# A change to a kernel

A Trainium2 kernel in Tile. Each change is traced through the code before it is run; then its result is given, and at the end why.

## The inputs

From the reference program:

~~~python
D_MODEL = 1024
BATCH = 1
SEQ = 512
DEPTH = 1
CHUNK = 64
QBLK = 128
N_MIXERS = 4
N_MEM = 256
ATT_HEADS = 16
ATT_HD = D_MODEL // ATT_HEADS
ML_HEADS = 4
ML_DK = D_MODEL // 2 // ML_HEADS
ML_DV = D_MODEL // ML_HEADS
GLA_HEADS = 4
GLA_DK = D_MODEL // 2 // GLA_HEADS
GLA_DV = D_MODEL // GLA_HEADS
GLA_RANK = 16
GLA_TAU = 16.0
XA_HEADS = 4
XA_HD = D_MODEL // XA_HEADS
D_FF = 2816
CONV_W = 3
DN_ALPHA = (2.0 * DEPTH) ** 0.25
DN_BETA = (8.0 * DEPTH) ** -0.25
LN_EPS = 1e-5
RMS_EPS = 1e-6
FOX_F_BIAS = 2.0
ML_F_BIAS = 3.0
SB_IN = 3 * D_MODEL
FOX_IN = 3 * D_MODEL + ATT_HEADS
ML_WIDTHS = [ML_HEADS * ML_DK, ML_HEADS * ML_DK, ML_HEADS * ML_DV, ML_HEADS * ML_DV, ML_HEADS, ML_HEADS]
GLA_WIDTHS = [GLA_HEADS * GLA_DK, GLA_HEADS * GLA_DK, GLA_HEADS * GLA_DV, GLA_HEADS * GLA_DV, GLA_RANK]
F32 = jnp.float32
HEAD_A = 64
N_HEADS_A = 8
C_A = N_HEADS_A * HEAD_A
R_DECAY = 64
R_ICLR = 64
R_VRES = 32
GN_EPS = HEAD_A * 1e-5
C_B = 512
C_C = 512
N_POOL_GROUPS = 4
def setup_inputs(seed=0):
    out = dict(first_inputs(seed))
    for name, value in second_inputs(seed + 1).items():
        if name != "x":
            out[name + "_2"] = value
    return out
def setup_inputs(seed=0):
    import zlib
    import numpy as np
    out = dict(_drawn_inputs(seed))
    spreads = {}
    factors = {'ffn_conv_b': 4.148,
     'rwkv_w_up_2': 28.766,
     'rwkv_a0_2': 4.333,
     'rwkv_k_k_2': 13.595,
     'rwkv_gn_b_2': 7.606,
     'rwkv_k_a_2': 2.693}
    for name, (base, spread) in spreads.items():
        noise = np.random.default_rng([zlib.crc32(name.encode()), seed]).standard_normal(out[name].shape)
        drawn = base * np.exp(spread * noise) if base else spread * noise
        out[name] = __import__('jax').numpy.asarray(drawn.astype(out[name].dtype))
    for name, factor in factors.items():
        out[name] = (out[name] * factor).astype(out[name].dtype)
    return out
~~~

## The kernel

This version passes the check below. Parts that the changes do not touch are left out, as marked.

~~~python
import math
import functools
from contextlib import ExitStack
import concourse.bass as bass
import concourse.tile as tile
from concourse import mybir
from concourse._compat import with_exitstack
from concourse.masks import make_identity
F32 = mybir.dt.float32
F32R = mybir.dt.float32r
I32 = mybir.dt.int32
AF = mybir.ActivationFunctionType
ALU = mybir.AluOpType
PSUM = bass.MemoryType.PSUM
P = 128
S = 512
D = 1024
KC = D // P
# ... lines 19 to 24 stand in the diff
ALPHA = 2.0 ** 0.25
LN_EPS = 1e-5
RMS_EPS = 1e-6
MAGIC = 0x5F3759DF
COLS = {}
_at = 0
for _n, _w in (("ffw0", 2 * NF), ("ffw1", 2 * NF), ("ffw2", 2 * NF), ("ffb", 2 * NF), ("mu", 17), ("w0", 4), ("a0", 4),
               ("k_k", 4), ("k_a", 4), ("r_k", 4), ("gn_w", 4), ("gn_b", 4), ("cw0", 4), ("cw1", 4), ("cw2", 4),
               ("pool_scale", 4), ("inv", 16)):
    COLS[_n] = _at
    _at += _w
C0 = float(math.exp(-0.5))
GN_EPS = 64e-5
def f32(ap):
    return ap.bitcast(F32)
class Split:
    def __init__(self, hi, lo):
# ... lines 42 to 50 stand in the diff
def model_kernel(ctx: ExitStack, tc: tile.TileContext, a: dict, out: bass.AP, dbg: dict):
    nc = tc.nc
    stop = dbg.get("stop")
    V, G, A, T = nc.vector, nc.gpsimd, nc.scalar, nc.tensor
    ctx.enter_context(tc.manual_schedule())
    const = ctx.enter_context(tc.tile_pool(name="const", bufs=1))
    wp = ctx.enter_context(tc.tile_pool(name="wp", bufs=1))
    big = ctx.enter_context(tc.tile_pool(name="big", bufs=1))
    sm = ctx.enter_context(tc.tile_pool(name="sm", bufs=1))
    psp = ctx.enter_context(tc.tile_pool(name="psp", bufs=1, space=PSUM))
    ALLS = slice(None)
# ... lines 62 to 68 stand in the diff
        return big.tile(shape, dt, tag="B", bufs=5, name=name)
    def big_split(name, shape):
        return Split(bigt(name + "h", shape), bigt(name + "l", shape))
    def sub(s, *idx):
        return Split(s.hi[idx], s.lo[idx])
    units = []
    spare_units = set()
    loaded, conved, taken, ringed, freed = [0], [0], [0], [0], [0]
# ... lines 77 to 80 left out
    def w_load():
        i = loaded[0]
        if i >= len(units) or i >= conved[0] + RAW * len(raw_of):
            return False
        raws[i] = raw_of[i % len(raw_of)]()
        u = units[i]
        nc.sync.dma_start(raws[i] if len(u.shape) == 2 else raws[i].rearrange("p (k m) -> p k m", m=M), u)
        loaded[0] += 1
        return True
    def w_conv():
# ... lines 91 to 106 left out
        A.copy(w.hi, raw)
        lo_of.tensor_tensor(w.lo, raw, f32(w.hi), ALU.subtract)
# ... lines 109 to 111 left out
    def w_take():
        i = taken[0]
        taken[0] += 1
        while i not in ready:
# ... lines 116 to 130 left out
    wait = dict(WAIT, **dbg.get("wait", {}))
# ... lines 132 to 148 left out
    def beside(gen, wait=0):
        back.append([gen, wait])
# ... lines 151 to 164 left out
        T.matmul(ps, l, r, start=start, stop=stop)
# ... lines 166 to 170 left out
    def mm3(ps, pairs, start=True, stop=True, ticks=True):
# ... lines 172 to 181 left out
    def split_to(x, hi, lo, eng=G):
# ... lines 183 to 185 left out
    def gemm_T(ps, w, x, t0=0, t1=S):
        wv = view(w, KC, P)
        mm3(ps, [(sub(wv, ALLS, k), sub(x, ALLS, k, slice(t0, t1))) for k in range(KC)])
    def chunk(x, n=S, tag="g"):
        ps = bank(tag, "ps_chunk")
# ... lines 191 to 193 left out
    def chunks_by_halves(tags, x):
        pss = [bank(t, "ps_lead") for t in tags]
        ws = [w_take() for _ in tags]
        for ps, w in zip(pss, ws):
# ... lines 198 to 204 left out
    def rsqrt(v, eps, fill=()):
        fill = list(fill)
        n = v.shape[1]
        new = lambda name: sm.tile([P, n], F32, tag=f"rs{n}", bufs=12, name=name)
        ve, nv, y, t = new("rs_v"), new("rs_n"), new("rs_y"), new("rs_t")
        V.tensor_scalar(ve, v, eps, None, ALU.add)
        V.tensor_scalar(nv, v, eps, -0.5, ALU.add, ALU.mult)
        V.tensor_scalar(y.bitcast(I32), ve.bitcast(I32), -0.5, float(MAGIC), ALU.mult, ALU.add)
        for _ in range(3):
            if n == 1:
                V.scalar_tensor_tensor(t, y, nv, y, ALU.mult, ALU.mult)
            else:
                V.tensor_tensor(t, y, y, ALU.mult)
                V.tensor_tensor(t, t, nv, ALU.mult)
            if fill:
                fill.pop(0)()
            V.scalar_tensor_tensor(y, t, 1.5, y, ALU.add, ALU.mult)
            if fill:
                fill.pop(0)()
        while fill:
            fill.pop(0)()
        return y
# ... lines 227 to 236 left out
    def rows_units(name, *steps):
        for n, cs in steps:
            for c in cs:
                if n:
                    spare_units.add(len(units))
                units.append(a[name][n, c])
    MEM_AT = 6
    for hp in range(NPAIR):
        if hp == MEM_AT:
            for u in range(2):
                spare_units.add(len(units))
                units.append(a["memT"][4 * u:4 * u + 4].rearrange("k p m -> p k m"))
        qk = [a["w_qk"][hp], a["w_qk"][NPAIR + hp]]
        v = lambda g: [a["w_v"][g, 0], a["w_v"][g, 1]]
        units += qk + v(0) if hp == 0 else qk + v((hp + 1) // 2) if hp % 2 and hp < 7 else qk
    units += [a["w_xk"][c] for c in range(8)]
    rows_units("w_o", (0, range(4)), (1, range(4)))
    units += [a["w_xv"][n, c] for n in range(2) for c in range(4)]
    units += [a["w_xq"][c] for c in range(8)]
    rows_units("w_xo", (0, range(3)), (1, range(3)), (0, [3]), (1, [3]))
    for f0, f1 in parts:
        for c in range(f0, f1):
            if c == KEEP_AT:
                rows_units("w_dn", (1, range(f0 // 2, f1 // 2)))
            units += [a["w_ff"][j] for j in (c, NF + c)]
        if f1 == NF:
            rows_units("w_dn", (0, range(f0 // 2, f1 // 2)))
        else:
            units += [a["w_dn"][n, c] for n in range(2) for c in range(f0 // 2, f1 // 2)]
    units += [a["w_in"][16]]
    units += [a["w_in"][4 * n + p] for p in (0, 1) for n in range(3)]
    units += [a["w_in"][c + i] for i in range(4) for c in (21, 25, 17, 29)]
    merge_units = lambda n: [u for d in range(0, 8, 2)
                             for u in (a["w_in"][41 + 8 * n + d], a["w_br"][n, d // 2], a["w_in"][42 + 8 * n + d])]
    units += merge_units(1)
    units += [a["w_in"][4 * n + p] for p in (2, 3) for n in range(3)]
    units += [a["w_in"][c + i] for i in POOLS for c in (33, 37)]
    units += [a["w_in"][12 + p] for p in range(4)]
    units += merge_units(2)
    units += [a["w_in"][41 + d] for d in range(KC)] + [a["w_br"][0, d] for d in range(4)]
    rows_units("w_out", (1, range(4)), (0, range(4)))
    xT = big_split("xT", [P, KC, S])
    yT = big_split("yT", [P, NPAIR, S])
    x_raw = {}
    at_ctx = ExitStack()
    at = at_ctx.enter_context(tc.tile_pool(name="at", bufs=1))
    def att(tag, bufs, name, shape=None, dt=F32):
        return at.tile(shape or [P, S], dt, tag=tag, bufs=bufs, name=name)
    def load_x(k):
        x_raw[k] = att("w", 5, "xr")
        nc.sync.dma_start(x_raw[k], a["xT"][k])
    def conv_x(k):
        xr = x_raw.pop(k)
        A.copy(xT.hi[:, k], xr)
        V.tensor_tensor(xT.lo[:, k], xr, f32(xT.hi[:, k]), ALU.subtract)
    om = const.tile([P, 17], F32, name="om")
# ... lines 293 to 299 stand in the diff
        V.tensor_scalar(oka, col("k_a", 0, 4), -1.0, 1.0, ALU.mult, ALU.add)
        nc.sync.dma_start(wup[0:64], a["w_up"])
        nc.sync.dma_start(wup[64:128], a["a_up"])
        G.memset(bd1, 0.0)
# ... lines 304 to 315 stand in the diff
    def first_load(c, o):
        nc.sync.dma_start(raw2[c][:, o], units[c][:, o])
    def first_conv(c, o):
        A.copy(first[c].hi[:, o], raw2[c][:, o])
        V.tensor_tensor(first[c].lo[:, o], raw2[c][:, o], f32(first[c].hi[:, o]), ALU.subtract)
    FIRST = [(0, slice(0, 256)), 0, (1, slice(0, 256)), 1, (0, slice(256, 1024)), 2, (1, slice(256, 1024)), 3, 4, 5, 6, 7]
    order = [f for f in FIRST if f not in (5, 6, 7)]
# ... lines 323 to 333 left out
    ready.update(enumerate(first))
    colp = const.tile([P, a["cols"].shape[1]], F32, name="colp")
    nc.sync.dma_start(colp, a["cols"])
    ident = const.tile([P, P], F32, name="ident")
    make_identity(nc, ident)
    masks = at.tile([P, 3, S], F32, name="masks")
    G.memset(masks, 0.0)
    for m, o in [(0, 0), (0, 384), (1, 384), (2, 128), (2, 384)]:
        G.affine_select(out=masks[:, m, o:o + P], in_=masks[:, m, o:o + P], pattern=[[-1, P]],
                        compare_op=ALU.is_gt, fill=1.0, base=0, channel_multiplier=1)
    def qk_tile(name):
        return att("qk", 7, name, dt=F32R)
    k_lo = [at.tile([P, S], F32R, name=f"kl{e}") for e in range(2)]
    for e in range(2):
        A.mul(k_lo[e][hrow(1 - e)], masks[hrow(1 - e), 0], 0.0)
    def gemm_q(ps=None):
        if ps is None:
            ps = chunk(xT)
        q = [qk_tile("q") for _ in range(2)]
        for e in range(2):
            A.copy(q[e][hrow(e)], ps[hrow(e)])
        for e in range(2):
            own = hrow(e)
            V.tensor_tensor(q[e][hrow(1 - e)], ps[own], f32(q[e][own]), ALU.subtract)
        return q
    def gemm_k(ps=None):
# ... lines 360 to 362 left out
        for o in range(2):
            for e in range(2):
                A.copy(k[e].hi[hrow((e + o) % 2)], ps[hrow(e)])
        for e in range(2):
            own = hrow(e)
            V.tensor_tensor(k[e].lo[own], ps[own], f32(k[e].hi[own]), ALU.subtract)
        return k
    vws = []
    def gemm_v(vs, t):
        if not vws:
            vws.extend(view(w_take(), 4, 256) for _ in range(2))
        ps = bank("g", "ps_v", [P, 2, 2, HD])
        mm3(ps.rearrange("p a b d -> p (a b d)"),
            [(sub(xT, ALLS, k, tok(t)), sub(vws[k // 4], ALLS, k % 4)) for k in range(KC)])
# ... lines 377 to 383 left out
    def attention(hp, q, k, vs):
# ... lines 385 to 389 left out
        def weights_of(pss, m):
            keep = att("keep", 2, "keep")
# ... lines 392 to 409 left out
        pss = [bank("a", "ps_s") for _ in range(2)]
# ... lines 411 to 414 left out
        yield wait["at0"]
        for e in range(2):
# ... lines 417 to 421 left out
            yield wait["at0"]
# ... lines 423 to 425 left out
            yield wait["at1"] if e == 0 else wait["at2"]
# ... lines 427 to 440 left out
        yield wait["at3"]
        group([(0, 2, 2), (0, 3, 2), (1, 2, 2), (1, 3, 2)])
        yield wait["at3"]
# ... lines 444 to 446 left out
        yield wait["at4"]
# ... lines 448 to 456 left out
    for hp in range(NPAIR):
# ... lines 458 to 466 left out
        else:
            pss = [bank("g", "ps_chunk") for _ in range(2)]
# ... lines 469 to 482 left out
        beside(attention(hp, q, k, vs[hp // 2]), wait["as"] if hp < NPAIR - 1 else wait["as7"])
# ... lines 484 to 491 left out
        ps = chunk(memT, M)
# ... lines 493 to 512 left out
    def add_residual(ps, t, n, scale=ALPHA):
# ... lines 514 to 517 left out
    def moments(t):
        mv = sm.tile([P, 2], F32, tag="mv", bufs=4, name="mv")
        V.bn_aggr(mv, stats[t])
        return mv
    def layer_norm(pool, t, g, b):
        mv = moments(t)
# ... lines 524 to 528 left out
        for n in range(2):
            cs = slice(512 * n, 512 * n + 512)
            V.scalar_tensor_tensor(half(t, n), tmp[:, cs], rs, b[:, cs], ALU.mult, ALU.add)
    def to_T(src, hT, t, c, diag=None):
        ps = bank("b", "ps_hT", [P, 4, P])
# ... lines 534 to 543 left out
    def gemm_rows(x, finish, room, plan=PLAN, kept=()):
# ... lines 545 to 550 left out
        pss = {}
# ... lines 552 to 588 left out
    def four(name, shape, dt=F32):
        return xa.tile(shape, dt, tag="four", bufs=2, name=name)
# ... lines 591 to 593 left out
    def finish_norm(pool, gb, hT):
        def finish(t, n, ps):
            add_residual(ps, t, n)
            row_stats(t, n)
            if n == 1:
                layer_norm(pool, t, *gb)
                beside(turn(hres[:, t], hT, t), wait["turn"])
        return finish
    def eight(name, shape):
        return xa.tile(shape, F32R, tag="eight", bufs=2, name=name)
# ... lines 604 to 608 left out
    for n in range(2):
        ws = [view(w_take(), 2, 512) for _ in range(4)]
        pss = [bank(t, "ps_v2") for t in ("gg", "gc")[n]]
# ... lines 612 to 625 left out
    def memory_head(h):
        pT = Split(four("pTh", [P, 2, S], F32R), four("pTl", [P, 2, S], F32R))
        prs = []
        for t0 in (0, 2):
# ... lines 630 to 633 left out
            mx, nm, sums, ri = (sm.tile([P, 2], F32, tag=n, bufs=4, name=n) for n in ("mx", "nm", "sums", "ri"))
# ... lines 635 to 671 left out
        ps = chunk(hT)
# ... lines 673 to 702 left out
    dram = ctx.enter_context(tc.tile_pool(name="dram", bufs=1, space=bass.MemoryType.DRAM))
    x2 = dram.tile([NT, P, D], F32, name="x2")
# ... lines 705 to 714 left out
        A.activation(c, ps, AF.Identity, scale=cw(2), bias=col("ffb", j))
# ... lines 716 to 718 left out
    def gated(f, cg, cv):
# ... lines 720 to 722 left out
        yield wait["gl" if end else "gate"]
# ... lines 724 to 732 left out
    for pi, (f0, f1) in enumerate(parts):
        if pi:
            run_ahead(spare_in(bigt("wxh", [P, 8, 512]), bigt("wxl", [P, 8, 512])))
        for f in range(f0, f1):
            if f == KEEP_AT:
                kept = kept_units()
            cs = []
            for isv in range(2):
                ps = lead.pop(0)() if lead else chunk(hT)
                cs.append(conv(f + NF * isv, ps))
            beside(gated(f, *cs))
# ... lines 744 to 747 left out
        def finish_down(t, n, ps):
            add_residual(ps, t, n, None if last else ALPHA)
            if last:
                row_stats(t, n)
                if n == 1:
                    layer_norm(ff, t, ln_g, ln_b)
                    if stop != "x2":
                        beside(second_in(t, *second_norm(t)), wait[f"sn{t}"])
        def second_norm(t):
            nc.sync.dma_start(x2[t], hres[:, t])
            ms = sm.tile([P, 2], F32, tag="ms2", bufs=4, name="ms")
            hp = ff.tile([P, D], F32, tag="hp", bufs=2, name="hp")
            for n in range(2):
                cs = slice(512 * n, 512 * n + 512)
                sq = ff.tile([P, 512], F32, tag="sq", bufs=2, name="sq")
                A.activation(sq, half(t, n), AF.Square, accum_out=ms[:, n:n + 1])
                G.tensor_tensor(hp[:, cs], half(t, n), pre[:, cs], ALU.mult)
            return ms, hp
        def second_in(t, ms, hp):
            ms2 = sm.tile([P, 1], F32, tag="ms", bufs=4, name="ms2")
            V.tensor_scalar(ms2, ms[:, 0:1], ms[:, 1:2], 1.0 / D, ALU.add, ALU.mult)
            nx = rsqrt(ms2, RMS_EPS)
            diag = None
            if t < NT - 1:
                A.mul(hp, hp, nx)
            else:
                diag = ff.tile([P, P], F32, tag="diag", bufs=1, name="diag")
                V.tensor_scalar(diag, ident, nx, None, ALU.mult)
            yield wait[f"st{t}"]
            yield from turn(hp, h3T, t, diag)
# ... lines 778 to 780 left out
        else:
            for n in range(2):
                pss = [bank(t, "ps_d") for t in ("aabb" if n == 0 else "gggc")]
                for f in range(f0, f1):
                    if (f - f0) % 2 == 0:
                        w = view(w_take(), 2, 512)
                    for t in range(NT):
                        mm3(pss[t], [(sub(gated_of(f), ALLS, tok(t)), sub(w, ALLS, (f - f0) % 2))], start=f == f0, stop=f == f1 - 1)
                    if (f - f0) % 2:
                        w_done()
                for t in range(NT):
                    finish_down(t, n, pss[t])
    if stop == "x2":
        dump([hres[:, t] for t in range(NT)])
        ff_ctx.close()
        return
    until(lambda: {0, 1} <= turned)
    hT = h3T()
    lead = chunks_by_halves("ggga", hT)
    until(lambda: len(turned) == NT)
    drain()
    ff_ctx.close()
    b2 = ctx.enter_context(tc.tile_pool(name="b2", bufs=1))
    def slot(name, shape=None, dt=F32):
        return b2.tile(shape or [P, S], dt, tag="p", bufs=19, name=name)
# ... lines 806 to 817 stand in the diff
        ps = proj_in()
        s = make(name)
        A.activation(s, ps, AF.Identity, scale=om[:, j:j + 1])
        V.scalar_tensor_tensor(s[:, 1:S], ps[:, 0:S - 1], col("mu", j), s[:, 1:S], ALU.mult, ALU.add)
        return s
    def silu(x, name, ps=False, make=temp):
        sg = make(name + "_s")
        A.activation(sg, x, AF.Sigmoid)
        (V if ps else G).tensor_tensor(sg, x, sg, ALU.mult)
        return sg
    NB2 = 2
# ... lines 829 to 844 stand in the diff
        for z, (o, b) in enumerate(((sg, "w0"), (ai, "a0"))):
            ps = bank("b", "ps_wa")
            T.matmul(ps, wup[hrow(z), tok(p)], wa[hrow(z)], start=True, stop=True)
            A.activation(o, ps, AF.Sigmoid, bias=col(b, p))
        sq = slot("sq")
        A.activation(sq, k, AF.Square, scale=col("k_k", p))
        cs = slot("cs")
        V.tensor_tensor_scan(cs, reset.rearrange("p c t -> p (c t)"), sg, 0.0, ALU.mult, ALU.add)
        yield wait["p1"]
        ps = bank("b", "ps_ss")
        for t in range(NT):
            T.matmul(ps[:, 2 * t:2 * t + 2], sq[:, tok(t)], bd1[:, :, 0], start=True, stop=True)
        ss = sm.tile([P, 8], F32, tag="ss", bufs=2, name="ss")
        V.tensor_scalar(ss, ps[:, 0:8], 1e-24, None, ALU.max)
        ri = rsqrt(ss, 0.0)
        rb = slot("rb", [P, 8, HD])
        A.copy(rb, ri.unsqueeze(2).to_broadcast([P, 8, HD]))
# ... lines 862 to 870 stand in the diff
        ps = bank("b", "ps_ri")
        for t in range(NT):
            T.transpose(ps[:, tok(t)], rb[:, 2 * t:2 * t + 2].rearrange("p a b -> p (a b)"), ident)
        kk = slot("kk")
        V.scalar_tensor_tensor(kk, k, col("k_k", p), ps, ALU.mult, ALU.mult)
# ... lines 876 to 884 stand in the diff
            T.matmul(ps, bd1r.rearrange("p a b -> p (a b)"), part, start=part is rk.hi, stop=part is rk.lo)
# ... lines 886 to 899 stand in the diff
            for t in range(NT):
# ... lines 901 to 943 stand in the diff
        G.memset(xt.rearrange("p j i -> p (j i)")[:, 0::33], 1.0)
        yield
        lo_ring[0] = G
        for j in range(31):
            n = 31 - j
            tm = b2.tile([64, 256], F32, tag="tm", bufs=1, name="tm")[:, 0:(j + 1) * n].rearrange("p (c i) -> p c i", i=n)
            V.tensor_tensor(tm, ab[:, j:j + 1, j + 1:32].to_broadcast([64, j + 1, n]),
                            xt[:, 0:j + 1, j:j + 1].to_broadcast([64, j + 1, n]), ALU.mult)
            V.tensor_tensor(xt[:, 0:j + 1, j + 1:32], xt[:, 0:j + 1, j + 1:32], tm, ALU.add)
# ... lines 953 to 1058 stand in the diff
        if b:
            yield from together(*[rwkv_out(p) for p in pairs])
    def new_y(name):
        ysplit.clear()
        ycur["t"] = bigt(name, [P, 2, 4, S])
    def y_split(i, x):
        yield wait["ysp"]
        split_to(x, ycur["t"][:, 0, i], ycur["t"][:, 1, i])
        ysplit.add(i)
    def rwkv_out(p):
        o = temp("yo")
        V.scalar_tensor_tensor(o, bvs[p], col("gn_b", p), zss.pop(p), ALU.add, ALU.mult)
        yield wait["yo"]
        ya[p] = split_to(o, slot("yah", dt=F32R), slot("yal", dt=F32R))
    def short_conv(i):
        ps = proj_in()
        cu = temp("cu")
        A.copy(cu, ps)
        ps = proj_in()
        V.tensor_tensor(cu, ps, cu, ALU.mult)
        y = temp("cy")
        A.activation(y, cu, AF.Identity, scale=col("cw2", i))
        for r in (1, 0):
            V.scalar_tensor_tensor(y[:, 2 - r:S], cu[:, 0:S - 2 + r], col(f"cw{r}", i), y[:, 2 - r:S], ALU.mult, ALU.add)
        ps = proj_in()
        V.tensor_tensor(y, ps, y, ALU.mult)
        zs = silu(proj_in(), "cz", ps=True)
        G.tensor_tensor(y, y, zs, ALU.mult)
        beside(y_split(i, y), 1)
    def pool(i, pw):
        x = temp("pu")
        A.copy(x, proj_in())
        pooled = {}
        beside(pool_window(i, x, pooled))
        zs = silu(proj_in(), "pz", ps=True)
        beside(pool_mix(i, pw, pooled, zs), wait["mix"])
    def pool_window(i, x, pooled):
# ... lines 1096 to 1098 left out
        while w < win:
            s2 = temp("ps2")
            G.tensor_tensor(s2[:, w:S], s[:, w:S], s[:, 0:S - w], ALU.add)
            G.tensor_copy(s2[:, 0:w], s[:, 0:w])
            s, w = s2, 2 * w
        yield wait[f"pw{i}"]
        V.scalar_tensor_tensor(s[:, win - 1:S], s[:, win - 1:S], 1.0 / win, x[:, win - 1:S], ALU.mult, ALU.subtract)
        V.tensor_tensor(s[:, 0:win - 1], s[:, 0:win - 1], col("inv", 0, win - 1), ALU.mult)
        V.tensor_tensor(s[:, 0:win - 1], s[:, 0:win - 1], x[:, 0:win - 1], ALU.subtract)
        pooled["h"] = split_to(s, temp("plh", dt=F32R), temp("pll", dt=F32R))
    def pool_mix(i, pw, pooled, zs):
        while not pooled:
            yield
        yield wait["mx"]
        ps = bank("b", "ps_mix")
        mm3(ps, [(sub(pw, ALLS, i), pooled["h"])], ticks=False)
        V.scalar_tensor_tensor(zs, ps, col("pool_scale", i), zs, ALU.mult, ALU.mult)
        yield from y_split(i, zs)
    def gate(g):
        A.activation(g, proj_in(), AF.Sigmoid)
        return g
    def merge(n):
        if "t" not in mT:
            mT["t"] = bigt("merged", [P, KC, S], F32)
        merged = mT["t"]
        y = [sub(Split(ycur["t"][:, 0], ycur["t"][:, 1]), ALLS, i) for i in range(4)] if n else ya
        for d in range(KC):
            g = gate(temp("gate")) if n else gates[:, d]
            if d % 2 == 0:
                w = w_take()
            wv = Split(*[x.rearrange("p (c k n) -> p c k n", c=2, k=4) for x in (w.hi, w.lo)])
            if n:
                until(lambda: len(ysplit) == 4)
            ps = bank("g", "ps_br")
            mm3(ps, [(sub(wv, ALLS, d % 2, k), y[k]) for k in range(4)])
            if d % 2:
                w_done()
            if n == 1:
                V.tensor_tensor(merged[:, d], ps, g, ALU.mult)
            else:
                V.tensor_tensor(g, ps, g, ALU.mult)
                G.tensor_tensor(merged[:, d], merged[:, d], g, ALU.add)
            if n == 0 and d > 1:
                fin(d - 2)
        if n == 0:
            fin(KC - 2)
            fin(KC - 1)
    mT = {}
    ya = [None] * 4
    ps = proj_in()
    A.activation(wa, ps, AF.Identity, scale=om[:, 16:17])
    V.scalar_tensor_tensor(wa[:, 1:S], ps[:, 0:S - 1], col("mu", 16), wa[:, 1:S], ALU.mult, ALU.add)
    A.activation(wa[0:64], wa[0:64], AF.Tanh)
    def rwkv_all():
        for b in range(2):
            yield from rwkv_steps(b)
    def rwkv_in(b):
        for p in (2 * b, 2 * b + 1):
            rkv[p] = tuple(shifted(4 * n + p, "rkv"[n], slot) for n in range(3))
    beside(rwkv_all())
    rwkv_in(0)
    new_y("yb")
    for i in range(4):
        short_conv(i)
    merge(1)
    rwkv_in(1)
    pw_raw = temp("pw_raw", [P, 4, P])
    nc.sync.dma_start(pw_raw, a["pool_w"].rearrange("g c d -> c g d"))
    pw = quad("pw", [P, 2, 4, P], F32R)
    pw = split_to(pw_raw, pw[:, 0], pw[:, 1])
    new_y("yp")
    for i in POOLS:
        pool(i, pw)
    for p in range(4):
        z = shifted(12 + p, "z", temp)
        zss[p] = silu(z, "z", make=slot)
        if p < 2:
            until(lambda: p in normed)
            beside(rwkv_out(p), 2)
    merge(2)
    gates = bigt("gates", [P, KC, S], F32)
    for d in range(KC):
        gate(gates[:, d])
    drain()
    if stop == "ya":
        for p in range(4):
            t = slot("dbg")
            V.tensor_tensor(t, f32(ya[p].hi), f32(ya[p].lo), ALU.add)
            nc.sync.dma_start(out[p], t)
        return
    mg = {}
    def fin(d):
        m = mT["t"][:, d]
        mg[d] = Split(mgh[:, d], slot("mgl", dt=F32R))
        A.copy(mg[d].hi, m)
        V.tensor_tensor(mg[d].lo, m, f32(mg[d].hi), ALU.subtract)
    post = quad("post", [P, D])
    nc.sync.dma_start(post, a["post_w"][0].partition_broadcast(P))
    run_ahead(spare_in(bigt("wxh", [P, 8, 512]), bigt("wxl", [P, 8, 512])))
    raw_of.append(lambda: quad("wr", [P, 1024]))
    mgh = bigt("mgh", [P, KC, S])
    merge(0)
    xr, oh = {}, {}
    def load_xr():
        for t in range(NT):
            xr[t] = [slot("xr") for _ in range(2)]
            for z in range(2):
                nc.sync.dma_start(xr[t][z], x2[t][:, 512 * z:512 * z + 512])
    def finish_out(t, n, ps):
        cs = slice(512 * n, 512 * n + 512)
        if n == 0:
            stats[t] = sm.tile([P, 2, 6], F32, tag="bn", bufs=4, name="bn")
        V.bn_stats(stats[t][:, n], ps)
        if n == 1:
            mv = moments(t)
            ms = sm.tile([P, 1], F32, tag="ms", bufs=4, name="ms")
            V.scalar_tensor_tensor(ms, mv[:, 0:1], mv[:, 0:1], mv[:, 1:2], ALU.mult, ALU.add)
        o = oh[t, n] = temp("oh")
        def scaled(z):
            z = slice(z, z + 512 // (1 + n))
            V.tensor_tensor(o[:, z], ps[:, z], post[:, cs][:, z], ALU.mult)
        if n == 0:
            scaled(0)
            return
        rs = rsqrt(ms, RMS_EPS, [functools.partial(scaled, z) for z in (0, 256)])
        for z in (1, 0):
            cs = slice(512 * z, 512 * z + 512)
            V.scalar_tensor_tensor(xr[t][z], oh[t, z], rs, xr[t][z], ALU.mult, ALU.add)
            nc.sync.dma_start(out[0, tok(t), cs], xr[t][z])
    gemm_rows(lambda k: mg[k], finish_out, (),
              PLAN2[:2] + [load_xr] + PLAN2[2:], kept_units())
def pack(inputs):
# ... lines 1231 to 1233 left out
    def cols(w):
        k, n = w.shape
        return w.reshape(k // P, P, n // P, P).transpose(2, 1, 0, 3).reshape(n // P, P, k)
    def rows(w, n, kc):
        k, m = w.shape
        return w.reshape(k // (P * kc), kc, P, m // n, n).transpose(3, 0, 2, 1, 4).reshape(m // n, k // (P * kc), P, kc * n)
    def tok(x):
        return x.T.reshape(x.shape[1] // P, P, x.shape[0])
# ... lines 1242 to 1260 left out
    inv = np.broadcast_to((1.0 / np.arange(1, 17)).astype(np.float32), (P, 16))
# ... lines 1262 to 1287 left out
~~~

## The check

Each version is built for the chip and then run in the instruction-level simulator with its race detector on. The run must end, and the outputs must be finite and agree with the reference within bounds. A version can fail by a data race, a semaphore race, a deadlock, NaN or inf, wrong values, a read of memory that it has not written, or a refusal by the build. The simulator fills memory that was never written with NaN and refuses most reads of bytes that still belong to an earlier tile. Tile gives a tile its slot at its first write; tiles of one tag take their slots in the order in which the code first writes them, while other ready work may be reordered; a deadlock over slots is found when the kernel is built.

## Change 1, to the kernel above

~~~diff
--- before.py
+++ after.py
@@ -19,6 +19,8 @@
 NT = S // P
 M = 256
 HD = 64
+CH = 64
+NCH = S // CH
 NPAIR = 8
 FF = 2816
 NF = FF // P
@@ -42,9 +44,9 @@
         self.hi, self.lo = hi, lo
 WAIT = {
     "quant": 1550, "turn": 4, "sn0": 1, "sn1": 4, "sn2": 5, "sn3": 3, "st0": 5, "st1": 4, "st2": 5, "st3": 4,
-    "gate": 4, "p1": 2, "p2": 5, "p3": 4, "p4": 3, "ac": 2, "tk": 1, "inv": 1, "invn": 3, "pw0": 4, "pw1": 4,
-    "pw2": 6, "pw3": 7, "mx": 4, "ysp": 1, "gl": 1, "xc": 3, "av": 4, "so0": 1, "so1": 1, "pp": 1, "su": 1,
-    "ss": 1, "sy": 1, "us": 5, "ye": 3, "yo": 3, "yt": 1, "at0": 1, "at1": 1, "at2": 1, "at3": 1, "at4": 1,
+    "gate": 4, "p1": 2, "p2": 5, "p3": 4, "p4": 3, "ac": 2, "tk": 2, "inv": 1, "invn": 3, "pw0": 4, "pw1": 4,
+    "pw2": 6, "pw3": 7, "mx": 4, "ysp": 1, "gl": 1, "xc": 4, "x1": 1, "x2": 2, "x3": 2, "so": 2, "mp": 2, "pp": 1,
+    "ss": 2, "us": 3, "ye": 4, "yo": 3, "yt": 1, "at0": 1, "at1": 1, "at2": 1, "at3": 1, "at4": 1,
     "at5": 2, "mh0": 2, "mh1": 3, "mh2": 1, "mh3": 2, "mh4": 1, "mix": 2, "as7": 2, "qa": 1650, "as": 1,
 }
 @with_exitstack
@@ -62,7 +64,7 @@
     tok = lambda t: slice(t * P, (t + 1) * P)
     rows = lambda c: slice(32 * c, 32 * c + 32)
     hrow = lambda e: slice(HD * e, HD * e + HD)
-    c3 = lambda x: x.rearrange("p (c t) -> p c t", t=32)
+    c3 = lambda x: x.rearrange("p (c t) -> p c t", t=CH)
     def bank(tag, name, shape=None):
         return psp.tile(shape or [P, S], F32, tag=tag, bufs={"g": 3, "a": 2, "b": 2, "c": 1}[tag], name=name)
     def bigt(name, shape, dt=F32R):
@@ -293,7 +295,6 @@
     oka = const.tile([P, 4], F32, name="oka")
     bd1 = const.tile([P, 2, HD], F32, name="bd1")
     bd1r = const.tile([P, 2, HD], F32R, name="bd1r")
-    tri = const.tile([P, 2, 32], F32, name="tri")
     wup = const.tile([P, 512], F32, name="wup")
     def small_constants():
         V.tensor_scalar(om, col("mu", 0, 17), -1.0, 1.0, ALU.mult, ALU.add)
@@ -304,12 +305,6 @@
         for e in range(2):
             G.memset(bd1[hrow(e), e], 1.0)
         G.tensor_copy(bd1r, bd1)
-        G.memset(tri, 1.0)
-        for c in range(4):
-            for z in range(2):
-                v = tri[rows(c), z]
-                G.affine_select(out=v, in_=v, pattern=[[1, 32]], compare_op=ALU.is_gt if z == 0 else ALU.is_ge,
-                                fill=0.0, base=0, channel_multiplier=-1)
     raw2 = [wp.tile([P, 1024], F32, tag="wr", bufs=RAW, name="wr") for _ in range(2)]
     first = [Split(wp.tile([P, 1024], F32R, tag="wh", bufs=CONV, name="wh"),
                    wp.tile([P, 1024], F32R, tag="wl", bufs=CONV, name="wl")) for _ in range(2)]
@@ -806,12 +801,21 @@
     def temp(name, shape=None, dt=F32):
         return b2.tile(shape or [P, S], dt, tag="e", bufs=6, name=name)
     def double(name):
-        return b2.tile([P, 16, 2, 32], F32, tag="d", bufs=2, name=name)
+        return b2.tile([P, NT, 4, CH], F32, tag="d", bufs=2, name=name)
     def quad(name, shape, dt=F32):
         return b2.tile(shape, dt, tag="q4", bufs=3, name=name)
-    reset = b2.tile([P, 16, 32], F32, name="reset")
+    reset = b2.tile([P, NCH, CH], F32, name="reset")
     G.memset(reset, 1.0)
     G.memset(reset[:, :, 0:1], 0.0)
+    tri = b2.tile([P, 2, CH], F32, name="tri")
+    id64 = b2.tile([P, CH], F32, name="id64")
+    G.memset(tri, 1.0)
+    for e in range(2):
+        for z in range(2):
+            v = tri[hrow(e), z]
+            G.affine_select(out=v, in_=v, pattern=[[1, CH]], compare_op=ALU.is_gt if z == 0 else ALU.is_ge,
+                            fill=0.0, base=0, channel_multiplier=-1)
+        G.tensor_copy(id64[hrow(e)], ident[hrow(e), hrow(e)])
     def proj_in():
         return lead.pop(0)() if lead else chunk(hT)
     def shifted(j, name, make):
@@ -829,16 +833,14 @@
     misc = bigt("misc", [P, 16, 2, P], F32)
     ar = misc[:, 0:8].rearrange("p (q z h) e d -> p q z (h e d)", q=2, z=2)
     vu = misc[:, 8:16]
-    states = b2.tile([P, 3, NB2, P], F32, name="states")
-    st, dk = [states[:, z] for z in range(2)], states[:, 2]
     wa = b2.tile([P, S], F32, name="wa")
-    pc = b2.tile([P, NB2, 16, 1], F32, name="pc")
+    pc = b2.tile([P, NB2, NCH, 1], F32, name="pc")
     rkv, bvs, keep = {}, {}, {}
     ycur, zss, ysplit, normed = {}, {}, set(), set()
-    kr = lambda c: slice(64 * (c % 2), 64 * (c % 2) + 32)
-    br = lambda c: slice(64 * (c % 2) + 32, 64 * (c % 2) + 64)
-    kbr = lambda c: slice(64 * (c % 2), 64 * (c % 2) + 64)
-    def rwkv_pair(p, ab, abd):
+    kr = lambda h: slice(CH * h, CH * h + CH)
+    ur = lambda h: slice(CH * (1 - h), CH * (1 - h) + CH)
+    sts = ar[:, :, 0].rearrange("p q (g d) -> p q g d", d=CH)
+    def rwkv_pair(p, ab, abd, a21):
         r, k, v = rkv.pop(p)
         q = p % NB2
         sg, ai = slot("sg"), slot("ai")
@@ -862,9 +864,9 @@
         km = slot("km")
         A.activation(km, ai, AF.Identity, scale=col("k_a", p), bias=oka[:, p:p + 1])
         G.tensor_tensor(km, k, km, ALU.mult)
-        dec = b2.tile([P, 16, 33], F32, tag="dec", bufs=1, name="dec")
+        dec = b2.tile([P, NCH, CH + 1], F32, tag="dec", bufs=1, name="dec")
         G.memset(dec[:, :, 0:1], 1.0)
-        A.activation(dec[:, :, 1:33], c3(cs), AF.Exp, scale=-C0)
+        A.activation(dec[:, :, 1:CH + 1], c3(cs), AF.Exp, scale=-C0)
         inv = slot("inv")
         A.activation(inv, cs, AF.Exp, scale=C0)
         yield wait["p2"]
@@ -876,9 +878,9 @@
         rk = slot("rk")
         V.scalar_tensor_tensor(rk, r, col("r_k", p), km, ALU.mult, ALU.mult)
         rk = split_to(rk, slot("rkh", dt=F32R), slot("rkl", dt=F32R), V)
-        G.tensor_copy(pc[:, q], dec[:, :, 32:33])
-        V.tensor_tensor(c3(ar[:, q, 0]), c3(kk), dec[:, :, 0:32], ALU.mult)
-        G.tensor_tensor(c3(ar[:, q, 1]), c3(r), dec[:, :, 1:33], ALU.mult)
+        G.tensor_copy(pc[:, q], dec[:, :, CH:CH + 1])
+        V.tensor_tensor(c3(ar[:, q, 0]), c3(kk), dec[:, :, 0:CH], ALU.mult)
+        G.tensor_tensor(c3(ar[:, q, 1]), c3(r), dec[:, :, 1:CH + 1], ALU.mult)
         yield wait["p3"]
         ps = bank("b", "ps_rk")
         for part in (rk.hi, rk.lo):
@@ -886,14 +888,16 @@
         bv = slot("bv")
         V.tensor_tensor(bv, ps, v, ALU.mult)
         bvs[p] = bv
+        th = lambda x: x.rearrange("p (t h i) -> p t h i", t=NT, h=2)
         bt, kb = slot("bt"), double("kb")
         V.scalar_tensor_tensor(bt, kk, -1.0, ai, ALU.mult, ALU.mult)
-        V.tensor_tensor(kb[:, :, 1], c3(bt), c3(inv), ALU.mult)
-        G.tensor_tensor(kb[:, :, 0], c3(km), c3(inv), ALU.mult)
+        V.tensor_tensor(kb[:, :, 1:3], th(bt), th(inv), ALU.mult)
+        G.tensor_tensor(kb[:, :, 0::3], th(km), th(inv), ALU.mult)
         kbh = double("kbh")
-        both = lambda x, h: x[:, 8 * h:8 * h + 8].rearrange("p c z i -> p c (z i)")
-        for h, eng in ((0, V), (1, G)):
-            eng.tensor_tensor(both(kbh, h), both(kb, h), pc[:, q, 8 * h:8 * h + 8].to_broadcast([P, 8, 64]), ALU.mult)
+        by_chunk = lambda x: x.rearrange("p t (h z) i -> p (t h) (z i)", h=2)
+        for o, eng in ((0, V), (4, G)):
+            eng.tensor_tensor(by_chunk(kbh)[:, o:o + 4], by_chunk(kb)[:, o:o + 4],
+                              pc[:, q, o:o + 4].to_broadcast([P, 4, P]), ALU.mult)
         yield wait["p4"]
         def tokens(src):
             ps = bank("b", "ps_tok", [P, 4, P])
@@ -901,43 +905,58 @@
                 T.transpose(ps[:, t], src[:, tok(t)], ident)
             return ps
         ps = tokens(v)
-        for c in range(4):
-            A.copy(vu[kr(c), c // 2::2, q], ps[rows(c)])
-        aa, arr = slot("aa", [P, 2, 8, 32]), slot("arr", [P, 2, 8, 32])
+        for h in range(2):
+            A.copy(vu[kr(h), h::2, q], ps[kr(h)])
+        aa, arr = ([slot(n, [P, NCH, CH]) for _ in range(2)] for n in ("aa", "arr"))
+        for o in (0, 4):
+            yield wait["tk"]
+            pss = [bank("b", "ps_ac", [P, 4, 2, CH]) for _ in range(2)]
+            for g in range(o, o + 4):
+                for e in range(2):
+                    T.matmul(pss[e][:, g - o], by_chunk(kb)[hrow(e), g], ar[hrow(e), q, :, CH * g:CH * g + CH],
+                             start=True, stop=True)
+            for e in range(2):
+                for n, d in ((0, aa), (1, arr)):
+                    V.tensor_tensor(d[e][:, o:o + 4], pss[e][:, :, n], tri[:, n:n + 1].to_broadcast([P, 4, CH]), ALU.mult)
         for e in range(2):
-            yield wait["tk"]
-            ps = bank("b", "ps_ac", [P, 8, 2, 32])
-            for g in range(16):
-                T.matmul(ps[64 * (g % 2):64 * (g % 2) + 64, g // 2], kb[hrow(e), g].rearrange("p z i -> p (z i)"),
-                         ar[hrow(e), q, :, 32 * g:32 * g + 32], start=True, stop=True)
-            for n, d in ((0, aa), (1, arr)):
-                V.tensor_tensor(d[:, e], ps[:, :, n], tri[:, n:n + 1].to_broadcast([P, 8, 32]), ALU.mult)
-            for j in range(2):
-                nc.sync.dma_start(abd[q, e, :, j].rearrange("g j i -> j g i"), aa[br(j), e])
+            for h in range(2):
+                for c in range(2):
+                    nc.sync.dma_start(abd[q, e, :, h, c].rearrange("t j i -> j t i"),
+                                      aa[e][rows(2 * (1 - h) + c), h::2, 32 * c:32 * c + 32])
+                nc.sync.dma_start(a21[rows(2 * h), q, 4 * e:4 * e + 4], aa[e][rows(2 * (1 - h)), h::2, 32:64])
         q0 = 32 * q
-        nc.sync.dma_start(ab[q0:q0 + 32], abd[q].rearrange("e g c j i -> (e g c) j i"))
+        nc.sync.dma_start(ab[q0:q0 + 32], abd[q].rearrange("e t h c j i -> (e t h c) j i"))
         yield wait["ac"]
         at_ = slot("at", [P, NT, P])
         A.copy(at_, tokens(ar[:, q, 0]))
         yield wait["tk"]
         kbt = []
         for h in range(2):
-            ps = tokens(kbh.rearrange("p c z i -> p (c z i)")[:, 512 * h:512 * h + 512])
+            ps = tokens(kbh.rearrange("p t z i -> p (t z i)")[:, 512 * h:512 * h + 512])
             kbt.append(slot("kbt", [P, 4, P]))
             A.copy(kbt[h], ps)
             yield wait["tk"]
-        keep[p] = (at_, kbt, aa, arr)
+        ps = bank("a", "ps_av", [P, NT, 2, CH])
+        for t in range(NT):
+            for e in range(2):
+                for h in range(2):
+                    T.matmul(ps[kr(h), t, e], aa[e][kr(h), 2 * t + h], vu[kr(h), 2 * t + h, q, hrow(e)],
+                             start=t == 0 and e == 0, stop=t == 3 and e == 1)
+        av = slot("av", [P, NT, P])
+        A.copy(av, ps.rearrange("p t e d -> p t (e d)"))
+        keep[p] = (at_, av, kbt, arr)
     def rwkv_steps(b):
         pairs = (2 * b, 2 * b + 1)
         ab = quad("ab", [64, 32, 32])
-        abd = dram.tile([NB2, 2, 8, 2, 32, 32], F32, name=f"abd{b}")
+        abd = dram.tile([NB2, 2, NT, 2, 2, 32, 32], F32, name=f"abd{b}")
         xtd = dram.tile([NB2, 2, NT, 4, 32, 32], F32, name=f"xtd{b}")
+        a21 = slot("a21", [P, NB2, 8, 32])
         def prepared(p):
             while p not in rkv:
                 yield
             if p % 2:
                 yield wait["pp"]
-            yield from rwkv_pair(p, ab, abd)
+            yield from rwkv_pair(p, ab, abd, a21)
         yield from together(*[prepared(p) for p in pairs])
         xt = quad("xt", [64, 32, 32])
         G.memset(xt, 0.0)
@@ -953,106 +972,122 @@
             if j % wait["invn"] == wait["invn"] - 1:
                 yield wait["inv"]
         lo_ring[0] = V
-        xc = quad("xc", [P, NB2, 8, 32])
+        xc = quad("xc", [P, 16, CH])
+        G.memset(xc[:, :, 0:32], 0.0)
         nc.sync.dma_start(xtd.rearrange("q e t c j i -> (q e t c) j i"), xt)
-        nc.sync.dma_start(xc, xtd.rearrange("q e t c j i -> (c j) q (e t) i"))
-        w1t, avs, scaled = {}, {}, []
-        def chunk_values(p):
-            at_, kbt, aa, arr = keep[p]
-            ps = bank("b", "ps_av", [P, NT, 2, HD])
-            for t in range(NT):
-                for e in range(2):
-                    for c in range(4):
-                        tb = 2 * t + c // 2
-                        T.matmul(ps[rows(c), t, e], aa[kr(c), e, tb], vu[kr(c), tb, p % NB2, hrow(e)], start=True, stop=True)
-            avs[p] = slot("av", [P, NT, P])
-            A.copy(avs[p], ps.rearrange("p t e d -> p t (e d)"))
+        for c in range(4):
+            nc.sync.dma_start(xc[rows(c), :, 32 * (c % 2):32 * (c % 2) + 32],
+                              xtd[:, :, :, c].rearrange("q e t j i -> j (q e t) i"))
+        yield wait["xc"]
+        xn, t1 = slot("xn", [P, 16, 32]), slot("t1", [P, 16, 32])
+        V.transpose(xn, xc[:, :, 0:32])
+        yield wait["x1"]
+        def blocks(l, r, of, to):
+            ps = bank("b", "ps_x", [P, 16, 32])
+            for n in range(16):
+                for h in range(2):
+                    T.matmul(ps[rows(2 * h + to), n], l[rows(2 * h + of), n], r[rows(2 * h + of), n], start=True, stop=True)
+            return ps
+        ps = blocks(a21.rearrange("p q n i -> p (q n) i"), xn, 0, 1)
+        A.copy(t1[rows(1)], ps[rows(1)])
+        V.tensor_copy(t1[rows(3)], ps[rows(3)])
+        yield wait["x2"]
+        ps = blocks(t1, xc[:, :, 32:64], 1, 0)
+        A.copy(xc[rows(0), :, 32:64], ps[rows(0)])
+        V.tensor_copy(xc[rows(2), :, 32:64], ps[rows(2)])
+        yield wait["x3"]
+        w1, mt = {}, {}
         def chunk_solve(p):
-            at_ = keep[p][0]
-            w1t[p] = slot("w1t", [P, NT, 4, 32])
-            for c in range(4):
-                ps = bank("b", "ps_w", [P, NT, 32])
+            at_, av = keep[p][:2]
+            q = p % NB2
+            pss = [bank("a", "ps_w", [P, NT, 2, CH]) for _ in range(2)]
+            for z, x in enumerate((at_, av)):
                 for t in range(NT):
                     for e in range(2):
-                        T.matmul(ps[hrow(e), t], at_[rows(c), t, hrow(e)], xc[rows(c), p % NB2, 4 * e + t], start=True, stop=True)
-                A.copy(w1t[p][:, :, c], ps)
-                if c == 1:
-                    yield wait["so0"]
-        yield wait["xc"]
+                        for h in range(2):
+                            T.matmul(pss[z][ur(h), t, e], xc[kr(h), 8 * q + 4 * e + t], x[kr(h), t, hrow(e)],
+                                     start=t == 0 and e == 0, stop=t == 3 and e == 1)
+            w1[p] = slot("w1", [P, NT, 2, CH])
+            A.copy(w1[p], pss[0])
+            for h, copy in ((0, A.copy), (1, V.tensor_copy)):
+                copy(vu[ur(h), h::2, q], pss[1][ur(h)].rearrange("p t e d -> p t (e d)"))
+        def chunk_maps(p):
+            kbt, arr = keep[p][2:]
+            q = p % NB2
+            dp = temp("dp", [P, NCH, CH])
+            G.tensor_tensor(dp, id64[:, None, :].to_broadcast([P, NCH, CH]), pc[:, q].to_broadcast([P, NCH, CH]), ALU.mult)
+            pss = [bank("b", "ps_m", [P, 2, NT, CH]) for _ in range(2)]
+            for t in range(NT):
+                for h in range(2):
+                    g = 2 * t + h
+                    for z in range(2):
+                        for e in range(2):
+                            T.matmul(pss[h][hrow(e), z, t], w1[p][ur(h), t, e],
+                                     arr[e][ur(h), g] if z else kbt[g // 4][ur(h), g % 4, hrow(e)],
+                                     start=t == 0 and z == 0, stop=t == 3 and z == 1)
+            mt[p] = slot("mt", [P, NCH, CH])
+            rt = ar[:, q, 1].rearrange("p (t h i) -> p t h i", t=NT, h=2)
+            for h in range(2):
+                V.tensor_tensor(mt[p][:, h::2], pss[h][:, 0], dp[:, h::2], ALU.add)
+                V.tensor_tensor(rt[:, :, h], pss[h][:, 1], rt[:, :, h], ALU.add)
+        def chunk_adds(p):
+            kbt = keep[p][2]
+            q = p % NB2
+            ps = bank("c", "ps_n", [P, NCH, CH])
+            for g in range(NCH - 1):
+                for e in range(2):
+                    T.matmul(ps[hrow(e), g], kbt[g // 4][:, g % 4, hrow(e)], vu[:, g, q, hrow(e)],
+                             start=g == 0, stop=g == NCH - 2)
+            A.copy(sts[:, q, 0:NCH - 1], ps[:, 0:NCH - 1])
         for p in pairs:
-            chunk_values(p)
-            yield wait["av"]
+            chunk_solve(p)
+            yield wait["so"]
         for p in pairs:
-            yield from chunk_solve(p)
-            yield wait["so1"]
-        G.memset(states[:, 0:2], 0.0)
-        def unit_scale(yt, va):
-            ri = rsqrt(va, GN_EPS)
-            G.tensor_tensor(yt, yt, ri.unsqueeze(2).to_broadcast([P, 4, HD]), ALU.mult)
-            scaled.append(yt)
-            yield
-        y = None
-        def outputs(g):
-            c, tb = g % 4, g // 2
-            s0 = st[g % 2]
-            for q, p in enumerate(pairs):
-                arr = keep[p][3]
-                T.matmul(y[rows(c), q], ar[:, q, 1, 32 * g:32 * g + 32], s0[:, q], start=True, stop=False)
-                for e in range(2):
-                    T.matmul(y[rows(c), q, hrow(e)], arr[kbr(c), e, tb], vu[kbr(c), tb, q, hrow(e)],
-                             start=False, stop=e == 1)
-        for g in range(16):
-            t, c = divmod(g, 4)
-            tb = g // 2
-            s0, s1 = st[g % 2], st[1 - g % 2]
-            ps = bank("a", "ps_u", [P, NB2, P])
+            chunk_maps(p)
+            chunk_adds(p)
+            yield wait["mp"]
+        for g in range(1, NCH - 1):
+            ps = bank("c", "ps_st", [P, NB2, CH])
             for q, p in enumerate(pairs):
                 for e in range(2):
-                    T.matmul(ps[br(c), q, hrow(e)], xc[rows(c), q, 4 * e + t], avs[p][rows(c), t, hrow(e)],
-                             start=q == 0 and e == 0, stop=g == 0 and q == 1 and e == 1)
-            if g:
-                for q, p in enumerate(pairs):
-                    T.matmul(ps[br(c), q], w1t[p][:, t, c], s0[:, q], start=False, stop=q == 1)
-            V.tensor_copy(vu[br(c), tb], ps[br(c)])
-            if g:
-                G.tensor_tensor(dk, s0, pc[:, :, g].to_broadcast([P, NB2, P]), ALU.mult)
-            yield wait["su"]
-            if g < 15:
-                ps = bank("a", "ps_st", [P, NB2, HD])
-                for q, p in enumerate(pairs):
-                    for e in range(2):
-                        T.matmul(ps[hrow(e), q], keep[p][1][tb // 4][kbr(c), tb % 4, hrow(e)], vu[kbr(c), tb, q, hrow(e)],
-                                 start=True, stop=True)
+                    T.matmul(ps[hrow(e), q], mt[p][hrow(e), g], sts[hrow(e), q, g - 1], start=q == 0, stop=q == 1)
+            V.tensor_tensor(sts[:, :, g], ps, sts[:, :, g], ALU.add)
+            yield wait["ss"]
+        ys = [bank("a", "ps_y", [P, NB2, NT, CH]) for _ in range(2)]
+        for g in range(1, NCH):
+            t, h = divmod(g, 2)
+            for q in range(2):
                 for e in range(2):
-                    d = s1[hrow(e), :, hrow(e)]
-                    if g:
-                        V.tensor_tensor(d, ps[hrow(e)], dk[hrow(e), :, hrow(e)], ALU.add)
-                    else:
-                        V.tensor_copy(d, ps[hrow(e)])
-            if c == 0:
-                y = bank("c", "ps_y", [P, NB2, P])
-            outputs(g)
-            yield wait["ss"] if c < 3 else wait["sy"]
-            if c < 3:
-                continue
-            mv = sm.tile([P, 4, 2], F32, tag="gmv", bufs=2, name="gmv")
-            for i in range(4):
-                bs = sm.tile([P, 6], F32, tag="gbs", bufs=4, name="gbs")
-                V.bn_stats(bs, y[:, i // 2, hrow(i % 2)])
-                V.bn_aggr(mv[:, i], bs)
-            yt = vu[:, 2 * t].rearrange("p q (e d) -> p (q e) d", e=2)
-            V.tensor_tensor(yt, y.rearrange("p q (e d) -> p (q e) d", e=2), mv[:, :, 0:1].to_broadcast([P, 4, HD]),
-                            ALU.subtract)
-            va = sm.tile([P, 4], F32, tag="gva", bufs=4, name="gva")
-            V.tensor_copy(va, mv[:, :, 1])
-            beside(unit_scale(yt, va), wait["us"])
+                    T.matmul(ys[e][kr(h), q, t], ar[hrow(e), q, 1, CH * g:CH * g + CH], sts[hrow(e), q, g - 1],
+                             start=q == 0 and g in (1, 2), stop=False)
+        for g in range(NCH):
+            t, h = divmod(g, 2)
+            for q, p in enumerate(pairs):
+                for e in range(2):
+                    T.matmul(ys[e][kr(h), q, t], keep[p][3][e][:, g], vu[:, g, q, hrow(e)],
+                             start=False, stop=g >= NCH - 2 and q == 1)
+        yt = vu.rearrange("p g q d -> p (g q d)")[:, 0:1024].rearrange("p (q t e d) -> p q t e d", q=2, t=NT, e=2)
+        mv = sm.tile([P, 2, 2, NT, 2], F32, tag="gmv", bufs=2, name="gmv")
+        for e in range(2):
+            for q in range(2):
+                for t in range(NT):
+                    bs = sm.tile([P, 6], F32, tag="gbs", bufs=4, name="gbs")
+                    V.bn_stats(bs, ys[e][:, q, t])
+                    V.bn_aggr(mv[:, e, q, t], bs)
+            for q in range(2):
+                V.tensor_tensor(yt[:, q, :, e], ys[e][:, q], mv[:, e, q, :, 0:1].to_broadcast([P, NT, CH]), ALU.subtract)
+        yield wait["us"]
+        va = sm.tile([P, 2, 2, NT], F32, tag="gva", bufs=2, name="gva")
+        V.tensor_copy(va, mv[:, :, :, :, 1])
+        ri = rsqrt(va.rearrange("p e q t -> p (e q t)"), GN_EPS).rearrange("p (e q t) -> p e q t", e=2, q=2)
+        for q in range(2):
+            for e in range(2):
+                G.tensor_tensor(yt[:, q, :, e], yt[:, q, :, e], ri[:, e, q].unsqueeze(2).to_broadcast([P, NT, CH]), ALU.mult)
         yield wait["ye"]
-        while len(scaled) < NT:
-            yield
         for q, p in enumerate(pairs):
             ps = bank("b", "ps_yT")
             for t in range(NT):
-                T.transpose(ps[:, tok(t)], vu[:, 2 * t, q], ident)
+                T.transpose(ps[:, tok(t)], yt[:, q, t].rearrange("p e d -> p (e d)"), ident)
             V.scalar_tensor_tensor(bvs[p], ps, col("gn_w", p), bvs[p], ALU.mult, ALU.add)
             normed.add(p)
             yield wait["yt"]
~~~

### Trace

**Step 1. The hunks.**
- Constants: `CH = 64`, `NCH = 8`, new `WAIT` keys, `c3` by 64.
- `tri` leaves `const` for `b2` at [P, 2, 64]; `id64`, `reset` [P, 8, 64] and `double` [P, 4, 4, 64] follow.
- `states` is removed; `sts` aliases `ar[:, :, 0]`; `kr`/`ur` replace `kr`/`br`/`kbr`.
- `rwkv_pair`: `dec`, `pc`, `kb`, `kbh`, two `aa`, two `arr`, `abd`, `a21`, and `ps_av` on tag "a".
- `rwkv_steps`: `xc` [P, 16, 64], `xn`, `t1`, `blocks`, `chunk_solve`, `chunk_maps`, `chunk_adds`, a state loop on tag "c", `ys` on tag "a", and `yt` in `vu`.

**Step 2. Row layout of `kb`.** `kb[:, :, 1:3]` takes `bt`, `kb[:, :, 0::3]` takes `km`. `by_chunk` groups four entries as (h z). For h=0, columns 0-63 are k and 64-127 are b; for h=1 they swap. Thus k sits in `kr(h)` and b in `ur(h)`. All four entries are written. `kbt[g // 4][:, g % 4]`: g=5 is t=2, h=1, flat 640 = 512 + 128, the second slice's index 1. It agrees.

**Step 3. `ps_ac`.** Two banks, [4, 2, 64] fp32 = 2048 bytes each. Do row tiles 0 and 64 share a bank? The Trainium skill's PSUM page says different row tiles writing one bank and quadrant collide. `pss[e]` with `kb[hrow(e), g]` gives each row tile its own bank. Every matmul has start=True on its own columns; this clears bits, not data, and nothing accumulates. `tri` is built per 64-row half, and both halves are written for z=0,1. The largest masked product is about exp(64·0.607) = exp(38.8), finite, so multiplying by zero gives zero.

**Step 4. `abd`, `ab`, `a21`.** For h=0, c=1 the DMA reads `aa[e]` rows(3), chunks 0,2,4,6, columns 32:64: b rows 32..63 against the second half. [32, 4, 32] matches "j t i". Partitions in `ab`: 2·4·2·2 = 32 per q. `a21[rows(2h)]` takes b rows 0..31 against columns 32..63, the off-diagonal block N12. Rows 1 and 3 of `a21` stay unwritten; step 6 checks who reads them.

**Step 5. `ps_av`.** `start=t == 0 and e == 0` holds once for each h. h=0 clears quadrants 0,1; h=1 clears 2,3. Later columns find clear bits and overwrite. Row tile `kr(h)` writes only quadrants of `kr(h)`, so two row tiles never meet in a quadrant. `vu[kr(h), h::2, q]` was copied earlier under the same index 2t+h.

**Step 6. The 64-wide inverse.** `G.memset(xc[:, :, 0:32])`, then the DMAs fill rows(0), rows(2) at 0:32 and rows(1), rows(3) at 32:64. `V.transpose` reads 0:32 on all rows: all written. The input has a row step of 64 elements in 32-wide runs, sixteen 32×32 blocks; the vector page describes block transposes, but the Trainium skill does not say how this strided form is taken.
`blocks(a21, xn, 0, 1)` reads rows 0 and 2 only, giving N12ᵀ·X11ᵀ in rows 1 and 3. Both are copied to `t1`. `blocks(t1, xc[:, :, 32:64], 1, 0)` reads rows 1 and 3, giving X11·N12·X22 in rows 0 and 2, columns 32:64. The recurrence `xt += ab * xt` makes X = (I−N)⁻¹, whose upper-right block is exactly X11·N12·X22. The unwritten rows of `a21` and `t1` are never read. Each bank is 2048 bytes; row tiles 0/64 (or 32/96) write different quadrants.

**Step 7. `chunk_solve`.** `xc[kr(h), 8q+4e+t]` matches the DMA order (q e t). Output goes to `ur(h)`, starts once per h. Rows in `kr(h)` of the other h are its own `ur`, so the bank is fully written before `A.copy(w1[p], pss[0])`. The u rows land in `vu[ur(h), h::2, q]`, disjoint from the v rows.

**Step 8. `chunk_maps` and `chunk_adds`.** Bank `pss[h]` sees only row tile `ur(h)`. Start: t=0, z=0, for e=0 and e=1, before any z=1 write, so clearing comes first in each quadrant pair. Mathematically, mt[d_in, d_out] = pc on the diagonal plus Σ w1·b̂, used as `lhsT`: correct orientation. `rt` becomes r + wᵀ·arr. `ps_n` writes g=0..6, and exactly 0:7 is read. `sts` overwrites `ar[:, q, 0]`; its last readers, `ps_ac` and `tokens(ar[:, q, 0])`, are traced in `rwkv_pair`, before. Each VectorE op takes one PSUM input. GpSimd operands (`dp`, `id64`, `pc`) are all SBUF.

**Step 9. State loop.** g=1: `mt[.., 1]` times `sts[.., 0]`, added to `sts[.., 1]`; g=3 likewise from 2; g=6 last. The initial state is zero, so slot 0 needs no map. Start at q=0 clears for each e; q=1 overwrites.

**Step 10. `ys` bits.** The first loop has no g=0. Does t=0, h=0 accumulate onto old data? g=1 starts quadrants 2,3; g=2 (t=1, h=0) starts 0,1 of each bank. Then the second loop's g=0 with start=False meets clear bits at t=0 in quadrants 0,1 and overwrites. Other g add. Starts precede all other writes in their quadrants; q=1 follows q=0. Stops at g=6 and g=7 cover both halves. `ys[e]` has only row tile e, later the full 128 rows, which overlap it.

**Step 11. Normalising.** `yt` covers `vu` elements 0..1023, chunks 0..3, written after every `vu` reader is traced. `ys` has no yield between allocation and last read. `mv`'s 16 groups are all filled; `rsqrt` sees n=16, a new tag of 12·64 bytes. The transpose of `yt[:, q, t]` gives (e d) by token, as `gn_w` expects.

**Step 12. Slots.** Tag "p" has 19. Per pair the preparation peak is r, v, ai, km, inv, kk, rk, rkh, rkl = 9; the late peak is bv, 2 aa, 2 arr, at, 2 kbt = 8, and `aa`'s readers precede `av`'s write. Together 9+8+a21 = 18. At `xn`: 14 kept + a21, xn = 16. More pressure comes if `rwkv_in(1)`, `zss` or `yah`/`yal` are traced then: six more would exceed 19. The new waits after preparation are fewer than the old sixteen-trip loop, so batch 0 ends earlier; the tick lines are left out, so this stays a residual risk.
Tag "e": `dp` adds one short use. Tags "a" and "b" pairs are taken and consumed without a yield between. Space: `states` frees 3072 bytes; `tri` and `id64` add less.

**Step 13. Removed names.** `br`, `kbr`, `st`, `dk`, `scaled`, "av", "so0", "su", "sy" have no printed remaining use. `at_` and `keep` indices ([:2], [2:], [3]) match the tuple.

**Step 14. Weighing.** No printed line gives a fault. The riskiest new access is `ys` at g=0 without a start; `start=q == 0 and g in (1, 2)` closes it. Residual risks are slot pressure on "p" and the strided transpose. The forecast is a pass.

Verdict before the run: it passes the check (chance of passing: 80 in 100).

### Result

The version deadlocked.

~~~text
DeadlockException: Deadlock detected!
Tile yal_10203 (needed by I-10205, InstTensorTensor from kernel.py::186) is waiting for a slot of tag 'p' of pool 'b2' (bufs=19); all of that tag's slots are held by a21_8999, arr_9490, arr_9491, arr_9722, arr_9723, at_9632, at_9875, av_9778, av_9993, bv_9394, bv_9655, kbt_9684, kbt_9711, kbt_9914, kbt_9943, yah_10132, yah_10202, yal_10133, z_s_10158.
If the tiles on a line above must be live at the same time, raise bufs= for their tag or give some of them another tag.
  line 1320, in kernel: build(nc, arrays, (1, S, D), {})
  line 1313, in build: with tile.TileContext(nc) as tc:
~~~

## Trying a fix

Step 12 names this risk. Here `a21_8999` and seven tiles per pair hold 15 of the 19 "p" slots; `yah`, `yal` and `z_s` tiles hold four when `yal_10203` asks, and a second `z_s` would make 21. A repair must move `a21`, one `av` and the later scratch elsewhere.

~~~diff
--- before.py
+++ after.py
@@ -924,5 +924,5 @@
                     nc.sync.dma_start(abd[q, e, :, h, c].rearrange("t j i -> j t i"),
                                       aa[e][rows(2 * (1 - h) + c), h::2, 32 * c:32 * c + 32])
-                nc.sync.dma_start(a21[rows(2 * h), q, 4 * e:4 * e + 4], aa[e][rows(2 * (1 - h)), h::2, 32:64])
+                nc.sync.dma_start(a21[q, e, :, h].rearrange("t j i -> j t i"), aa[e][rows(2 * (1 - h)), h::2, 32:64])
         q0 = 32 * q
         nc.sync.dma_start(ab[q0:q0 + 32], abd[q].rearrange("e t h c j i -> (e t h c) j i"))
@@ -943,5 +943,8 @@
                     T.matmul(ps[kr(h), t, e], aa[e][kr(h), 2 * t + h], vu[kr(h), 2 * t + h, q, hrow(e)],
                              start=t == 0 and e == 0, stop=t == 3 and e == 1)
-        av = slot("av", [P, NT, P])
+        if q:
+            av = double("av").rearrange("p t z i -> p (t z i)")[:, 0:512].rearrange("p (t d) -> p t d", t=NT)
+        else:
+            av = slot("av", [P, NT, P])
         A.copy(av, ps.rearrange("p t e d -> p t (e d)"))
         keep[p] = (at_, av, kbt, arr)
@@ -951,5 +954,5 @@
         abd = dram.tile([NB2, 2, NT, 2, 2, 32, 32], F32, name=f"abd{b}")
         xtd = dram.tile([NB2, 2, NT, 4, 32, 32], F32, name=f"xtd{b}")
-        a21 = slot("a21", [P, NB2, 8, 32])
+        a21 = dram.tile([NB2, 2, NT, 2, 32, 32], F32, name=f"a21{b}")
         def prepared(p):
             while p not in rkv:
@@ -979,6 +982,9 @@
             nc.sync.dma_start(xc[rows(c), :, 32 * (c % 2):32 * (c % 2) + 32],
                               xtd[:, :, :, c].rearrange("q e t j i -> j (q e t) i"))
+        for h in range(2):
+            nc.sync.dma_start(xc[rows(2 * h), :, 32:64], a21[:, :, :, h].rearrange("q e t j i -> j (q e t) i"))
         yield wait["xc"]
-        xn, t1 = slot("xn", [P, 16, 32]), slot("t1", [P, 16, 32])
+        xnt = double("xnt").rearrange("p t z i -> p (t z i)")
+        xn, t1 = [xnt[:, o:o + 512].rearrange("p (n i) -> p n i", i=32) for o in (0, 512)]
         V.transpose(xn, xc[:, :, 0:32])
         yield wait["x1"]
@@ -989,5 +995,5 @@
                     T.matmul(ps[rows(2 * h + to), n], l[rows(2 * h + of), n], r[rows(2 * h + of), n], start=True, stop=True)
             return ps
-        ps = blocks(a21.rearrange("p q n i -> p (q n) i"), xn, 0, 1)
+        ps = blocks(xc[:, :, 32:64], xn, 0, 1)
         A.copy(t1[rows(1)], ps[rows(1)])
         V.tensor_copy(t1[rows(3)], ps[rows(3)])
@@ -998,4 +1004,5 @@
         yield wait["x3"]
         w1, mt = {}, {}
+        w1s = double("w1").rearrange("p t z i -> p (t z i)")
         def chunk_solve(p):
             at_, av = keep[p][:2]
@@ -1008,5 +1015,5 @@
                             T.matmul(pss[z][ur(h), t, e], xc[kr(h), 8 * q + 4 * e + t], x[kr(h), t, hrow(e)],
                                      start=t == 0 and e == 0, stop=t == 3 and e == 1)
-            w1[p] = slot("w1", [P, NT, 2, CH])
+            w1[p] = w1s[:, 512 * q:512 * q + 512].rearrange("p (t e i) -> p t e i", t=NT, e=2)
             A.copy(w1[p], pss[0])
             for h, copy in ((0, A.copy), (1, V.tensor_copy)):
~~~

Thirteen kept tiles plus four `yah`/`yal` and two `z_s` make exactly 19. `a21` goes through DRAM into unused blocks of `xc`; the odd `av`, `xn` with `t1`, and both `w1` use tag "d" after `kb` and `kbh`, assuming the even pair stays ahead. No SBUF is added. Tag "e" in batch 1, the unprinted scheduling lines and the strided transpose remain the main risks; a pass is likelier than not. Chance of passing: 70 in 100.

The patched version passed the check.

The run confirms that the shortage on "p" is gone, not which hunk was needed; the patched version was not run on a chip. The patch cures the fault and keeps the 64-wide chunks. It gives up the direct SBUF copy into `a21`, now a DRAM round trip. "A repair must move" is too strong: holding the z loop and its `rwkv_out` back until batch 1 frees tiles is another place.

## Why change 1 failed

A tile needs a free slot of its tag, and a slot becomes free only after the last use of the tile in it. Both rules come from slot allocation; the message applies them to `bufs=19`. Before the change each pair kept six tiles of the tag after preparation, with one `aa` and one `arr`, so two pairs kept twelve. That left room for six `yah`, `yal` and z tiles and one of scratch. The releases that batch 1 would give likely stand later in the manual order.

On a chip. The build stops while the instructions are being ordered, so no program exists and nothing reaches a chip.

The trace in hindsight. Step 12 went wrong. It wrote that "six more would exceed 19" and then set this aside because "batch 0 ends earlier". That argument does not settle the question: batch 1 is the holder, and an earlier end of batch 0 may let batch 1 begin sooner, but also `rwkv_out(0)` and `rwkv_out(1)`, whose tiles add to the count.

By the trace's own figure of 16 with `xn`, the four output tiles, held until `merge(0)`, alone already reach 20. Nothing printed makes the output loop wait for batch 1, because `until(lambda: p in normed)` is asked only for `p < 2`. The step never compared the old kept count of 12 with the new 15. Step 14 then ranked the accumulation bits in `ys` as the riskiest access and called the slots residual. The patched version lowers the kept count to 13.

To carry over. When a change adds kept tiles to a shared tag in one of two overlapping generators, add their held tiles to those the main line keeps to its last stage, and look for a printed wait that keeps the two apart. Without one, a total above `bufs` of tiles that can be live at the same time is a fault to forecast where the needed releases stand later in the manual order.
